# A change to a kernel

A Trainium2 kernel in raw Bass. Each change is traced through the code before it is run; then its result is given, and at the end why.

## The inputs

From the reference program:

~~~python
D_MODEL = 1024
BATCH = 1
SEQ = 512
DEPTH = 2
DEC_BATCH = 8
DEC_SEQ = 4
PAST_LEN = 2048
PAGE_SIZE = 128
N_EVEN = (DEPTH + 1) // 2
N_ODD = DEPTH // 2
D_SCONV = D_MODEL // 2
SCONV_W = 3
RET_HEADS = 4
RET_DK = (D_MODEL // 2) // RET_HEADS
RET_DV = RET_DK
RET_CHUNK = 128
ROPE_BASE = 10000.0
NSA_HEADS = 16
NSA_KV = 4
NSA_GROUP = NSA_HEADS // NSA_KV
NSA_DH = D_MODEL // NSA_HEADS
CMP_LEN = 32
CMP_STRIDE = 16
CMP_HIDDEN = 2 * NSA_DH
SLC_BLOCK = 64
SLC_TOPN = 16
WINDOW = 512
Q_BLOCK = 128
D_FF = 256 * ((8 * D_MODEL // 3 + 255) // 256)
FFN_W = 3
ALPHA = (2.0 * DEPTH) ** 0.25
BETA = (8.0 * DEPTH) ** -0.25
LN_EPS = 1e-5
NEG_INF = -1e30
FORCE_BONUS = 1e4
EVEN_SPLITS = [D_SCONV, D_SCONV, D_SCONV, RET_HEADS * RET_DK, RET_HEADS * RET_DK, RET_HEADS * RET_DV, RET_HEADS * RET_DV]
D_IN_EVEN = sum(EVEN_SPLITS)
D_MIX_EVEN = D_SCONV + RET_HEADS * RET_DV
ODD_SPLITS = [NSA_HEADS * NSA_DH] + [NSA_KV * NSA_DH] * 6 + [3 * NSA_HEADS]
~~~

The reference program's inputs, by name, type and shape:

~~~text
x_prompt: float32 [1, 512, 1024]
x_sample: float32 [8, 4, 1024]
state_sconv: float32 [1, 8, 2, 512]
state_ret: float32 [1, 8, 4, 128, 128]
cache_cmp_k: float32 [1, 160, 128, 4, 64]
cache_cmp_v: float32 [1, 160, 128, 4, 64]
cache_slc_k: float32 [1, 160, 128, 4, 64]
cache_slc_v: float32 [1, 160, 128, 4, 64]
cache_win_k: float32 [1, 8, 512, 4, 64]
cache_win_v: float32 [1, 8, 512, 4, 64]
state_ffn_conv: float32 [2, 8, 2, 2816]
page_table: int32 [8, 16]
w_in_even: float32 [1, 1024, 3584]
sconv_w: float32 [1, 3, 512]
sconv_b: float32 [1, 512]
ret_gn_g: float32 [1, 512]
w_out_even: float32 [1, 1024, 1024]
w_in_odd: float32 [1, 1024, 2608]
cmp_pe: float32 [1, 2, 32, 64]
cmp_w1: float32 [1, 2, 2048, 128]
cmp_w2: float32 [1, 2, 128, 64]
w_out_odd: float32 [1, 1024, 1024]
ln_mix_g: float32 [2, 1024]
ln_mix_b: float32 [2, 1024]
ffn_w_up: float32 [2, 1024, 5632]
ffn_conv_w: float32 [2, 3, 2816]
ffn_conv_b: float32 [2, 2816]
ffn_w_down: float32 [2, 2816, 1024]
ln_ffn_g: float32 [2, 1024]
ln_ffn_b: float32 [2, 1024]
~~~

## The kernel

This version passes the check below. Parts that the changes do not touch are left out, as marked.

~~~python
from contextlib import ExitStack
import numpy as np
import concourse.bass as bass
from concourse import mybir
F32 = mybir.dt.float32
F32R = mybir.dt.float32r
I32 = mybir.dt.int32
ALU = mybir.AluOpType
ACT = mybir.ActivationFunctionType
AX = mybir.AxisListType
MAP = 53080
D = 1024
SEQ, NB, NT = 512, 8, 4
NS = NB * NT
T = SEQ + NS
HT = T // 2
KC = D // 128
# ... lines 18 to 20 left out
PAST, PAGE = 2048, 128
NPG = PAST // PAGE
# ... lines 23 to 30 left out
ALPHA = 4.0 ** 0.25
# ... lines 32 to 45 left out
        self.sem, self.n = sem, len(names)
        self.index = {name: k for k, name in enumerate(names)}
    def at(self, name, r=0):
        return r * self.n + (self.index[name] + 1)
def layout_consts():
# ... lines 51 to 88 left out
    pair, b2, tt = t // 8, t // 4 % 2, t % 4
# ... lines 90 to 103 left out
KEEP = ["ident", "mean_d", "causal", "cmp_mask", "cmp_valid", "head_of_row", "token_of_row", "heads_sum",
# ... lines 105 to 107 left out
def build(nc, A):
    ctx = ExitStack()
    with ctx:
        def sem(name):
            return ctx.enter_context(nc.semaphore(name))
        ptab = ctx.enter_context(nc.sbuf_tensor("ptab", [1, NB * NPG], I32))
        ps = ctx.enter_context(nc.psum_tensor("ps", [128, 8, 512], F32))
        map_at = (nc.sbuf_base + 31) // 32 * 32
        WG = KC * 48
        BIG_AT = 2 * KC * T
        RING_AT = BIG_AT + 28 * T
        SLOTS_AT = RING_AT + 8 * 1024
        GATES_AT = SLOTS_AT + 4 * 4096
        REST_AT = GATES_AT + 2 * WG
        def place(name, start, end, dtype):
            return start, end, nc.alloc_sbuf_tensor_at(name, [128, end - start], dtype, offset=map_at + 4 * start)
        F = [place("big", BIG_AT, RING_AT, F32), place("ring", RING_AT, SLOTS_AT, F32), place("slots", SLOTS_AT, GATES_AT, F32),
             place("gates_w", GATES_AT, GATES_AT + WG, F32), place("rest", REST_AT, MAP, F32)]
# ... lines 126 to 131 stand in the diff
            return t[:, at - start:at - start + n]
        def alloc(n, base=None):
            b = top if base is None else base
            b[0] += n
            return span(F, b[0] - n, n)
        def as_f32(v):
            return v.bitcast(F32)
        def by_chunk(v, k):
            return v.rearrange("p (k t) -> p k t", k=k)
        xhs, xls = (by_chunk(span(R, k * KC * T, KC * T), KC) for k in range(2))
        big, bigs = (by_chunk(span(v, BIG_AT, 28 * T), 28) for v in (F, R))
        split = span(R, RING_AT, 4 * 1024).rearrange("p (s h n) -> p s h n", s=2, h=2)
        raw_at = RING_AT + 4 * 1024
        raw = [span(F, raw_at + (3 - s) * 1024, 1024) for s in range(4)]
        slots = span(F, SLOTS_AT, 4 * 4096).rearrange("p (s n) -> p s n", s=4)
        wg = span(F, GATES_AT, WG)
        wg_l, wg_h = (by_chunk(span(R, GATES_AT + k * WG, WG), KC) for k in range(2))
        y_at = GATES_AT - KC * T
        y = by_chunk(span(F, y_at, KC * T), KC)
# ... lines 151 to 156 stand in the diff
        K = {}
        at = 0
        for k in KEEP:
# ... lines 160 to 165 stand in the diff
        for k, n in VECS:
            K[k] = vec_all[:, at:at + n]
            at += n
# ... lines 169 to 171 left out
        e = [SLOTS_AT]
# ... lines 173 to 175 left out
        at = 0
# ... lines 177 to 182 left out
        rope_t = alloc(T, e)
# ... lines 184 to 215 left out
        ln_first, ln_shift_sum, ln_shift, ln_z01, ln_w = (
            sem(n) for n in ("ln_first", "ln_shift_sum", "ln_shift", "ln_z01", "ln_w"))
# ... lines 218 to 223 left out
        def half(v):
            return v.rearrange("p (h t) -> p h t", h=2)
# ... lines 226 to 228 left out
        def feed(eng, part, name, take, gap=None):
# ... lines 230 to 253 left out
        def pset(s):
            return ps[:, 2 * s:2 * s + 2, 0:HT]
        rope_pe = sem("rope_pe")
        RD = Steps(sem("rope_dve"), ["sin", "cos", "add"])
# ... lines 258 to 333 left out
        slot_in = [sem(f"slot_in{s}") for s in range(4)]
        kv_store = sem("kv_store")
        NP = Steps(sem("prep_pe"), ["gate", "gT", "grow", "V0", "V1", "V2", "V3", "F", "k1", "v1", "k2", "v2"])
        NA = Steps(sem("prep_act"), ["sig", "V0", "V2", "C", "Bk", "hk", "Bv", "hv"])
        ND = Steps(sem("prep_dve"), ["C", "X", "gtok", "gm", "grow", "V1", "V3", "F", "ca0", "cb0", "prek", "ca1", "cb1", "prev", "kcc", "vcc"])
# ... lines 339 to 350 left out
        half_of = [slice(0, 64), slice(64, 128)]
        q_in, out_free = sem("q_in"), sem("out_free")
        XP = Steps(sem("smp_pe"), ["ck0", "ck1", "k20", "k21", "sc", "cv0", "J", "v20", "ss0", "ss1", "ws", "cv1",
                                   "tc", "ts0", "ts1", "tw", "ts2", "ts3", "v21", "pv0", "pv1", "po"])
        XD = Steps(sem("smp_dve"), ["pre0", "pre1", "kc0", "kc1", "cmx", "crc", "cp", "pre2", "pj", "im", "sc1", "sc2",
                                    "eq", "tri", "r1", "gt", "r2", "rk", "mk", "cf", "pg", "vc0", "sv", "sf", "smx",
# ... lines 357 to 359 left out
        XQ = sem("qb_ready")
        win_in = sem("win_in")
# ... lines 362 to 367 stand in the diff
                                                               skip_runtime_bounds_check_because="a page table holds pages")
            for g, v in enumerate(pages):
                eng.dma_start(slots[:, slot, (first + g) * 256:(first + g + 1) * 256],
                              A[cache][bass.ds(v, 1), :, :].rearrange("a p n -> (a p) n")).then_inc(landed or slot_in[slot], 16)
        def key_pages(sp, r, last):
            def after(name):
                sp.wait_ge(XP.sem, XP.at(name, r))
                sp.sem_inc(turn, 1)
# ... lines 376 to 378 left out
            if not last:
                after("ss0")
                load_pages(sp, "cmp_k", 0, r, 0, ahead=1)
            after("cv1")
            load_pages(sp, "slc_v", 3, r, 1, 0, NPG // 2, landed=half_in)
            if not last:
                load_pages(sp, "cmp_k", 1, r, 1, ahead=1)
        def feed_in1(eng, part, take):
# ... lines 387 to 406 left out
        def NSA_PE(pe, product):
# ... lines 408 to 493 left out
            def o(R, u, i, gp):
# ... lines 495 to 505 left out
                if br:
                    blocks = slice(32 * i, 32 * i + 32)
# ... lines 508 to 511 left out
            def two_rounds(i, last):
                for gp in range(2):
                    end = last and gp == 1
                    R = i * 2 + gp
                    for u in U:
                        if u < 6:
                            s(R, u + 2, gp)
                        elif not end:
                            s(R, u + 2, 1 - gp)
                        t(R, u)
# ... lines 522 to 527 stand in the diff
            s(0, 1, 0)
            for h in range(2):
                pe.wait_ge(CD.sem, CD.at(f"mul{h}"))
                for q2 in range(2):
                    for g2 in range(2):
                        for gp in range(2):
                            tile = q2 * 4 + g2 * 2 + gp
                            mm = pe.transpose(ps[:, 4 + 2 * h + tile // 4, tile % 4 * 128:tile % 4 * 128 + 128],
                                              prob_c[:, h, g2, q2, 4 * gp:4 * gp + 4, :].rearrange("p x n -> p (x n)"), K["ident"])
                mm.then_inc(cmp_t, 1)
            pe.wait_ge(cmp_copy, 2)
            for i in range(4):
# ... lines 540 to 559 stand in the diff
                    pe.wait_ge(XA.sem, XA.at(f"h{b}", r))
                    hg = hid_s[b].rearrange("p (g h n) -> p g h n", g=2, h=2)
                    for g2 in range(2):
                        mm = pe.matmul(ps[64 * g2:64 * g2 + 64, 4, b * 256:b * 256 + 254].rearrange("p (g n) -> p g n", g=2),
# ... lines 564 to 577 stand in the diff
                    pe.wait_ge(XA.sem, XA.at(f"h{2 + b}", r))
                    for g in range(4):
                        mm = pe.matmul(ps[0:NCMP, 5, b * 256 + g * 64:b * 256 + g * 64 + 64], hid_s[b][:, g * 128:g * 128 + NCMP],
                                       w2[:, 1, :], start=True, stop=True)
                    mm.then_inc(XP.sem, 1)
                for b in range(2):
                    pe.wait_ge(slot_in[b], 256 * (2 + 2 * r))
                pages = [slots[:, b, :].rearrange("p (pg g n) -> p pg g n", pg=NPG, g=2) for b in range(2)]
                for t in (2, 3, 0, 1):
# ... lines 587 to 589 left out
                    for g in range(2):
                        for b in range(2):
                            pe.matmul(ps[64 * b:64 * b + 64, t, :].rearrange("p (pg n) -> p pg n", pg=4), qb[:, b, g, :],
# ... lines 593 to 612 left out
                pe.wait_ge(XD.sem, XD.at("pg", r))
                pe.transpose(ps[0:NCMP, 6, 256:384], pc[:, 0:NCMP], K["ident"]).then_inc(XP.sem, 1)
                pe.wait_ge(XD.sem, XD.at("sP", r))
                for q in range(4):
                    if q == 2:
# ... lines 618 to 620 left out
                        pe.transpose(ps[0:32, 4, 128:256], sc_w[:, 512:544], K["ident"]).then_inc(XP.sem, 1)
# ... lines 622 to 645 left out
                pe.wait_ge(slot_in[2], 256 * (2 + 2 * r))
                pe.wait_ge(slot_in[3], 384 * r + 384)
# ... lines 648 to 662 left out
            product("out1", lambda k: (bigs[:, ATT_H + k, :], bigs[:, ATT_L + k, :]), lambda k: pe.wait_ge(att_lo, 1 + k // 4), shift=2)
        def NSA_ACT(act, take, hi):
# ... lines 665 to 667 left out
            for t in (0, 2):
                act.wait_ge(NP.sem, NP.at(f"V{t}"))
                act.activation(v_nat_p[:, :, t, :], ps[:, t, :].rearrange("p (v n) -> p v n", v=2), ACT.Copy).then_inc(NA.sem, 1)
# ... lines 671 to 683 left out
            def q_copy(row, gp):
                act.activation(q_st[gp].unsqueeze(1), big[:, bass.ds(row, 1), 0:SEQ], ACT.Copy).then_inc(q_in, 1)
# ... lines 686 to 695 left out
            def ta(R, u):
# ... lines 697 to 699 left out
                act.activation(pt_b[u % 2][:, 0:8, :].rearrange("p (k t) n -> p k (t n)", k=2)[:, :, 0:n], ps[:, 5:7, 0:n],
                               ACT.Copy).then_inc(UN.sem["ta"], 1)
            def round_(i, gp, last):
                R = i * 2 + gp
                if gp == 0:
                    q_copy(i + 4, 1)
                elif not last:
                    q_copy(i + 1, 0)
                for u in U:
# ... lines 709 to 714 stand in the diff
            act.wait_ge(ND.sem, ND.at("vcc"))
            q_copy(0, 0)
            act.sem_inc(out_free, 1)
            act.sem_inc(UN.sem["ta"], LEAD["ta"])
# ... lines 719 to 722 left out
            for h in range(2):
                act.wait_ge(cmp_t, h + 1)
                act.activation(pt_cmp[:, 8 * h:8 * h + 8, :].rearrange("p (k t) n -> p k (t n)", k=2),
                               ps[:, 4 + 2 * h:6 + 2 * h, :], ACT.Copy).then_inc(cmp_copy, 1)
            e(0, 0)
            with act.Fori(0, 3) as i:
                round_(i, 0, False)
# ... lines 730 to 754 stand in the diff
                act.wait_ge(XP.sem, XP.at("tw", r))
                act.activation(pt4(4), ps[:, 5, :], ACT.Copy)
                act.activation(pt_fw[0:32, :], ps[0:32, 4, 128:256], ACT.Copy).then_inc(XA.sem, 1)
                act.wait_ge(XP.sem, XP.at("ts2", r))
                act.activation(pt4(2), ps[:, 2, :], ACT.Copy).then_inc(XA.sem, 1)
                act.wait_ge(XP.sem, XP.at("ts3", r))
                act.activation(pt4(3), ps[:, 3, :], ACT.Copy)
                act.activation(pt_fs[0:32, :], ps[0:32, 6, 384:512], ACT.Copy).then_inc(XA.sem, 1)
            with act.Fori(0, 4) as r:
                pair(r)
# ... lines 765 to 767 left out
            for u in range(2):
                act.activation(bigs[:, ATT_H + 4 * u:ATT_H + 4 * u + 4, :], big[:, 4 * u:4 * u + 4, :], ACT.Copy).then_inc(att_hi, 1)
            hi(PB["out1"] + 1, 1, PB["out1"] // 4 + 1)
        def NSA_DVE(ve, take, lo):
# ... lines 772 to 794 left out
            ve.tensor_reduce(growv, grow_m, AX.X, ALU.add).then_inc(ND.sem, 1)
# ... lines 796 to 798 left out
            ve.wait_ge(NP.sem, NP.at("F"))
            ve.tensor_copy(fresh_v[0:32, :, :], ps[0:32, 4, :].rearrange("p (v n) -> p v n", v=2)).then_inc(ND.sem, 1)
            ve.wait_ge(cmp_zero, 2)
            for v in range(2):
# ... lines 803 to 806 left out
                ve.tensor_tensor(cb, cb, ps[:, b0 + 1, 129:130], ALU.add).then_inc(ND.sem, 1)
# ... lines 808 to 810 left out
                ve.tensor_tensor(hid_p[:, :, 0:31], ps[:, (6, 0)[v], 0:128].rearrange("p (g n) -> p g n", g=4)[:, :, 0:31],
                                 bs_p[:, :, 1:32], ALU.add).then_inc(ND.sem, 1)
# ... lines 813 to 817 left out
            for h in range(2):
# ... lines 819 to 825 left out
                ve.tensor_tensor(rows_c[:, h, :, :], rows_c[:, h, :, :], nmax_c[:, h, :].unsqueeze(2).to_broadcast([128, 32, 32]),
                                 ALU.add).then_inc(CD.sem, 1)
# ... lines 828 to 836 left out
            def a(R, u):
# ... lines 838 to 841 left out
                ve.tensor_tensor(d, d, K["causal"].unsqueeze(1).to_broadcast([128, 2, 128]), ALU.add).then_inc(UN.sem["dm"], 1)
                UN.done(ve, "dm", R, u)
                ve.tensor_reduce(nmax[:, br, :], ps[:, 2 * br:2 * br + 2, 0:n], AX.X, ALU.max, negate=True).then_inc(UN.sem["mx"], 1)
            def b(i, gp, u):
                R = i * 2 + gp
# ... lines 847 to 851 left out
                ve.tensor_tensor(fac[:, br, :].unsqueeze(1), fac[:, br, :].unsqueeze(1),
                                 gtok[:, qt, bass.ds(i + 4 * gp, 1), 2 * br:2 * br + 2], ALU.mult).then_inc(UN.sem["fa"], 1)
# ... lines 854 to 858 left out
            def round_(i, gp, last):
                R = i * 2 + gp
                for u in U:
# ... lines 862 to 875 stand in the diff
                    if c >= 2:
                        ve.wait_ge(XP.sem, XP.at(f"k2{b}", r))
                    ve.tensor_tensor(hid_s[b].rearrange("p (g n) -> p g n", g=4)[:, :, 0:NCMP],
                                     ps[:, 2 * b, :].rearrange("p (g n) -> p g n", g=4)[:, :, 0:NCMP],
                                     bs_s[b].rearrange("p (g n) -> p g n", g=4)[:, :, 1:NC], ALU.add).then_inc(XD.sem, 1)
# ... lines 881 to 896 stand in the diff
                step("im", ve.tensor_reduce(score, pj[:, 0:132].rearrange("p (m n) -> p m n", n=4), AX.X, ALU.add))
                step("sc1", ve.tensor_tensor(score, score, pj[:, 4:136].rearrange("p (m n) -> p m n", n=4)[:, :, 0], ALU.add))
                step("sc2", ve.tensor_tensor(score, score, K["bonus"], ALU.add))
# ... lines 900 to 903 left out
                step("r1", ve.tensor_reduce(rank_a, cmpx, AX.X, ALU.add))
                step("gt", ve.tensor_tensor(cmpx, other, own, ALU.is_gt))
                step("r2", ve.tensor_reduce(rank_b, cmpx, AX.X, ALU.add))
                step("rk", ve.tensor_tensor(rank_a, rank_a, rank_b, ALU.add))
                step("mk", ve.tensor_scalar(rank_a, rank_a, TOPN - 0.5, NEG, ALU.is_gt, ALU.mult))
                step("cf", ve.tensor_copy(s_fac[:, 0:1].unsqueeze(1), growv[:, 0:1, bass.ds(r, 1)]))
                ve.tensor_scalar(pc[:, 0:NCMP], pc[:, 0:NCMP], s_fac[:, 0:1], None, ALU.mult).then_inc(XD.sem, 1)
# ... lines 911 to 916 stand in the diff
                                 ps[:, 0:4, :].rearrange("p k (m n) -> p (k m) n", n=64),
                                 rank_a[:, 0:32].unsqueeze(2).to_broadcast([128, 32, 64]), ALU.add).then_inc(XD.sem, 1)
# ... lines 919 to 924 stand in the diff
                step("wf", ve.tensor_tensor(sc_w[:, 512:544].unsqueeze(1), ps[:, 7, 256:288].unsqueeze(1), fm, ALU.add))
                ve.tensor_reduce(s_nm[:, 2:3], sc_w, AX.X, ALU.max, negate=True).then_inc(XD.sem, 1)
                for k, (name, buf) in enumerate((("s", sc_s), ("w", sc_w))):
                    f = s_fac[:, 1 + k:2 + k]
                    ve.wait_ge(XA.sem, XA.at(name + "e", r))
# ... lines 930 to 940 stand in the diff
                src = ps[:, 7, 256:512].rearrange("p (G b g h j t) -> p G b g h j t", G=2, b=2, g=2, h=2, j=4)
                for g in range(2):
                    for h in range(2):
# ... lines 944 to 951 stand in the diff
                ve.tensor_tensor(bigs[:, ATT_L + 4 * u:ATT_L + 4 * u + 4, :], big[:, 4 * u:4 * u + 4, :],
                                 as_f32(bigs[:, ATT_H + 4 * u:ATT_H + 4 * u + 4, :]), ALU.subtract).then_inc(att_lo, 1)
            lo(PB["out1"] + 1, 1, None)
        def NSA_POOL(po, stores, hist_store):
            po.wait_ge(ln_x, 16)
            po.dma_start(w1, A["w1"]).then_inc(w1_in, 16)
# ... lines 958 to 964 left out
            po.wait_ge(ND.sem, ND.at("F"))
# ... lines 966 to 973 left out
            po.sem_inc(smp_zero, 1)
            def pair(r):
                prev = not (isinstance(r, int) and r == 0)
                if prev:
                    po.wait_ge(XP.sem, XP.at("pv1", r - 1))
                    po.wait_ge(win_out, 128 * r)
                for g in range(2):
                    for h in range(2):
                        src = big[64 * h:64 * h + 64, 4 * g:4 * g + 4, bass.ds(SEQ + r * 8, 8)].rearrange("p j (b t) -> p b j t", b=2)
                        c0 = g * 32 + h * 16
                        op = po.tensor_copy(qb[64 * h:64 * h + 64, :, g, c0:c0 + 16].rearrange("p b (j t) -> p b j t", j=4), src)
                op.then_inc(XQ, 1)
                for b in range(2):
                    load_pages(po, "cmp_v", 2 + b, r, b)
                for b in range(2):
                    po.dma_start(win_k[:, b, :, :], A["win_k"][bass.ds(r * 2 + b, 1), :, :, :].rearrange("a p g n -> (a p) g n")).then_inc(win_in, 16)
                    for q in range(2):
                        po.dma_start(big[:, 12 + 2 * b + q, 0:512].rearrange("p (t n) -> p t n", t=2),
                                     A["win_v"][bass.ds(r * 2 + b, 1), 2 * q:2 * q + 2, :, :].rearrange("a t p n -> p (a t) n")).then_inc(win_in, 16)
                def selected(b):
                    po.wait_ge(XP.sem, XP.at(f"cv{b}", r))
                    po.sem_inc(turn_v, 1)
                    load_pages(po, "slc_v", 2 + b, r, b, (0, NPG // 2)[b], (NPG, NPG // 2)[b])
                selected(0)
                po.wait_ge(win_in, 96 * (r + 1))
                po.sem_inc(turn_v, 1)
                for b in range(2):
                    po.dma_start(A["o_win_k"][bass.ds(r * 2 + b, 1), :, :, 0:W - NT].rearrange("a p g n -> (a p) g n"),
                                 win_k[:, b, :, NT:W]).then_inc(win_out, 16)
                    ov = A["o_win_v"][bass.ds(r * 2 + b, 1), :, :]
                    wv = big[:, 12 + 2 * b:14 + 2 * b, 0:512]
                    po.dma_start(ov[:, 0:124, :].rearrange("a p n -> (a p) n"), wv[NT:128, 0, 0:256]).then_inc(win_out, 16)
                    po.dma_start(ov[:, 124:252, :].rearrange("a p n -> (a p) n"), wv[:, 0, 256:512]).then_inc(win_out, 16)
                    po.dma_start(ov[:, 252:508, :].rearrange("a (t p) n -> p (a t) n", t=2),
                                 wv[:, 1, :].rearrange("p (t n) -> p t n", t=2)).then_inc(win_out, 16)
                selected(1)
# ... lines 1010 to 1017 left out
        def _(sp):
# ... lines 1019 to 1022 left out
            def stream(name, first=False):
                w = A["w_" + name]
                count = dict((g[0], g[1]) for g in GEMMS)[name]
                if name.startswith("down"):
                    with sp.Fori(0, 2) as i:
                        for q in range(12):
                            m, part = q // 3, q % 3
# ... lines 1030 to 1059 left out
            sp.wait_ge(out_done, 16 * (KC // 2))
        @block.tensor
        def _(pe):
# ... lines 1063 to 1073 left out
            def product(name, rhs, ready=None, gap=None, shift=None):
                count = dict((g[0], g[1]) for g in GEMMS)[name]
                if name.startswith("down"):
                    layer = int(name[-1])
                    for i in range(2):
                        for q in range(12):
                            m, part = q // 3, q % 3
# ... lines 1081 to 1181 left out
            def sample_outputs_gap():
# ... lines 1183 to 1185 left out
                for h in range(RH):
# ... lines 1187 to 1189 left out
                    for b in range(NB):
                        cs = slice(h * 32 + b * NT, h * 32 + b * NT + NT)
# ... lines 1192 to 1205 left out
                        pe.wait_ge(RD.sem, RD.at("add", 7))
# ... lines 1207 to 1255 left out
        def _(act):
# ... lines 1257 to 1331 left out
            def norm(r, name):
                pp = 3 if name.startswith("down") else 1
                shift, delta = ln_row(r, 3), ln_row(r, 0)
# ... lines 1335 to 1405 left out
        def _(ve):
            def lo(n, s, turn, size=1024):
                ve.wait_ge(w_hi, n + 1)
                ve.tensor_tensor(split[:, s % 2, 1, 0:size], raw[s][:, 0:size], as_f32(split[:, s % 2, 0, 0:size]),
                                 ALU.subtract).then_inc(w_lo, 1)
            def take_odd(name, i, s, scale=None):
                ve.wait_ge(pieces, PB[name] + i * 4 + (s + 1))
                dst = big[:, bass.ds(i * 4 + s, 1), :].rearrange("p a (h t) -> p (a h) t", h=2)
                if scale is None:
                    ve.tensor_copy(dst, pset(1)).then_inc(freed[1], 1)
                else:
                    ve.tensor_scalar(dst, pset(1), scale, None, ALU.mult).then_inc(freed[1], 1)
            lo(0, 0, 1)
            for k in range(KC):
                ve.wait_ge(x0_hi, k + 1)
                ve.tensor_tensor(xls[:, k, :], big[:, 20 + k, :], as_f32(xhs[:, k, :]), ALU.subtract).then_inc(x0_lo, 1)
# ... lines 1422 to 1426 left out
            def rope_gap(n):
                ve.wait_ge(rope_pe, n + 1)
                if n:
                    ve.wait_ge(RD.sem, RD.at("add", n - 1))
# ... lines 1431 to 1434 left out
                ve.tensor_tensor(big[:, n, :], big[:, n, :], rope_t, ALU.add).then_inc(RD.sem, 1)
# ... lines 1436 to 1464 left out
            def retention_gap(g):
# ... lines 1466 to 1472 left out
                elif g < 12:
                    if g == 4:
                        ve.wait_ge(RD.sem, RD.at("add", 7))
# ... lines 1476 to 1488 left out
            def new_states(h):
                for u in range(2):
# ... lines 1491 to 1493 left out
                    ve.scalar_tensor_tensor(out=st, in0=st, scalar=float(gam4[h]),
                                            in1=ps[:, (2 * h + u) % 2, :].rearrange("p (b e) -> p b e", b=4),
                                            op0=ALU.mult, op1=ALU.add).then_inc(st_s, 1)
# ... lines 1497 to 1499 left out
            ve.tensor_tensor(bigs[:, MIX_L[0]:MIX_L[3] + 1, :], big[:, HZ:HZ + 4, :], as_f32(bigs[:, MIX_H:MIX_H + 4, :]),
                             ALU.subtract).then_inc(mix_lo, 1)
            ve.wait_ge(wg_hi, 1)
            ve.tensor_tensor(wg_l.rearrange("p k n -> p (k n)"), wg, as_f32(wg_h.rearrange("p k n -> p (k n)")), ALU.subtract).then_inc(wg_lo, 1)
            def head_lo(h):
                ve.wait_ge(mix_hi, 2 + h)
                ve.tensor_tensor(bigs[:, MIX_L[4 + h], :], big[:, QZ + h, :], as_f32(bigs[:, MIX_H + 4 + h, :]),
                                 ALU.subtract).then_inc(mix_lo, 1)
            def gn_center(h):
                o = big[:, QZ + h, :]
                ve.wait_ge(GN["mean"], h + 1)
                ve.tensor_tensor(half(o), half(o), ps[:, 4:6, 0:HT], ALU.subtract).then_inc(GN["cen"], 1)
# ... lines 1512 to 1534 left out
            head_lo(RH - 1)
            def norm(r, name):
                pp = 3 if name.startswith("down") else 1
                shift = ln_row(r, 3)
                def first_rows(m):
                    ve.wait_ge(pieces, PB[name] + (m + 1) * pp)
# ... lines 1541 to 1549 stand in the diff
                    ve.scalar_tensor_tensor(out=y[:, m, :], in0=as_f32(xhs[:, m, :]), scalar=float(ALPHA), in1=y[:, m, :],
                                            op0=ALU.mult, op1=ALU.add).then_inc(ln_w, 1)
                for n in range(8 * pp):
# ... lines 1553 to 1559 left out
                    else:
                        ve.wait_ge(pieces, PB[name] + (m + 1) * pp)
                        ve.wait_ge(ln_w, 12 * r + 2 * (m - 2) + 2)
                        ve.tensor_tensor(half(y[:, m, :]), half(y[:, m, :]), pset(m % 2), ALU.add).then_inc(freed[m % 2], 1)
                    if m == 1:
                        ve.wait_ge(ln_shift, r + 1)
                        ve.wait_ge(ln_first, 2 * r + 2)
                        for k in range(2):
                            ve.tensor_tensor(y[:, k, :], y[:, k, :], shift, ALU.subtract).then_inc(ln_z01, 1)
# ... lines 1569 to 1572 left out
                ve.tensor_tensor(half(ln_row(r, 1)), ps[:, 6:8, 0:HT], half(shift), ALU.subtract).then_inc(ln_v, 1)
# ... lines 1574 to 1576 left out
                for m in range(KC + 1):
                    if m < KC:
                        if m < CEN_POOL:
                            ve.wait_ge(ln_cen_pool, CEN_POOL * r + m + 1)
                        else:
                            ve.wait_ge(ln_cen, (KC - CEN_POOL) * r + m - CEN_POOL + 1)
                        ve.scalar_tensor_tensor(out=y[:, m, :], in0=y[:, m, :], scalar=K["ln_g"][:, 8 * r + m:8 * r + m + 1],
                                                in1=ln_row(r, 1), op0=ALU.mult, op1=ALU.mult).then_inc(ln_nrm, 1)
                    if m and r < 3:
                        ve.wait_ge(ln_hi, 8 * r + m)
                        ve.scalar_tensor_tensor(out=xls[:, m - 1, :], in0=y[:, m - 1, :], scalar=K["ln_b"][:, 8 * r + m - 1:8 * r + m],
                                                in1=as_f32(xhs[:, m - 1, :]), op0=ALU.add, op1=ALU.subtract).then_inc(ln_x, 1)
                    if CEN_POOL <= m + 2 < KC:
                        ve.wait_ge(ln_delta, r + 1)
                        ve.tensor_tensor(y[:, m + 2, :], y[:, m + 2, :], ln_row(r, 0), ALU.subtract).then_inc(ln_cen, 1)
                if r < 3:
                    lo(*next_piece(name, 8 * pp - 1))
            def ffn(layer):
# ... lines 1595 to 1597 left out
                def row(jb, u, peeled):
# ... lines 1599 to 1606 left out
                    ve.tensor_scalar(c, a[:, 0:CO], w[:, 0:1], w[:, 3:4], ALU.mult, ALU.add).then_inc(fd.sem, 1)
                    for q in (1, 2):
                        ve.wait_ge(fd.sem, fd.at(f"c{q - 1}", j + base))
                        ve.scalar_tensor_tensor(out=c, in0=a[:, q:q + CO], scalar=w[:, q:q + 1], in1=c,
                                                op0=ALU.mult, op1=ALU.add).then_inc(fd.sem, 1)
# ... lines 1612 to 1615 left out
                    ve.tensor_tensor(half(h), half(ffn_g[:, u, :]), pset(1), ALU.mult).then_inc(freed[1], 1)
                    ve.wait_ge(hid_hi, j + base + 1)
                    ve.tensor_tensor(hid_l[:, bass.ds(j, 1), :], h.unsqueeze(1), as_f32(bigs[:, bass.ds(j, 1), :]),
                                     ALU.subtract).then_inc(hid_lo, 1)
# ... lines 1620 to 1634 left out
        def _(po):
# ... lines 1636 to 1642 left out
            for c in range(4):
# ... lines 1644 to 1653 left out
                po.tensor_scalar(conv_c[:, 0:CO], conv_u[:, 0:CO], sw[:, c, 0:1], sw[:, c, 3:4], ALU.mult, ALU.add).then_inc(ya.sem, 1)
                for q in (1, 2):
                    po.tensor_scalar(conv_d, conv_u[:, q:q + CO], sw[:, c, q:q + 1], None, ALU.mult).then_inc(ya.sem, 1)
                    po.wait_ge(ya.sem, ya.at(f"t{q}", c))
                    po.tensor_tensor(conv_c[:, 0:CO], conv_c[:, 0:CO], conv_d, ALU.add).then_inc(ya.sem, 1)
# ... lines 1659 to 1740 left out
def kernel(**inputs):
    import concourse.bacc as bacc
    from concourse.bass_utils import run_bass_kernel_spmd
    I = {k: np.asarray(v) for k, v in inputs.items()}
# ... lines 1745 to 1796 left out
    R = run_bass_kernel_spmd(nc, [arrays], core_ids=[0]).results[0]
    R = {n: np.asarray(R["out_" + n]) for n in OUTS}
    yT = R["o_x"].transpose(2, 1, 0).reshape(T, D)
    def conv_states(v, n):
        rows = v.transpose(2, 1, 0).reshape(18, n)
# ... lines 1802 to 1815 left out
~~~

## The check

Each version is built for the chip and then run in the instruction-level simulator with its race detector on. The run must end, and the outputs must be finite and agree with the reference within bounds. A version can fail by a data race, a semaphore race, a deadlock, NaN or inf, wrong values, a read of memory that it has not written, or a refusal by the build. The simulator fills memory that was never written with NaN and refuses most reads of bytes that still belong to an earlier tile. The race detector takes semaphore waits and drains, with what follows from them, as order. Queue order serves between TensorE's matmuls and transposes, except in the row-tile case below; on another engine it does not order a compute instruction's write after an earlier compute instruction's read, whatever the distance. It also counts as data races, when nothing orders them, two engines on one PSUM bank and 32-partition quadrant, reads included; two matmuls from different row tiles of one tiling mode into one bank and quadrant; and two Pool instructions in which different Q7 cores both read or both write the same 16 partitions, the cores being counted from each operand's start partition. A wait on an engine's compute instruction covers its earlier compute instructions. Most reads of SBUF or PSUM bytes last written under another tensor's name are refused, padding included.

## Change 1, to the kernel above

~~~diff
--- before.py
+++ after.py
@@ -126,6 +126,10 @@
         R = [place("x_parts", 0, BIG_AT, F32R), place("big_parts", BIG_AT, RING_AT, F32R),
              place("piece_parts", RING_AT, RING_AT + 4 * 1024, F32R), place("hidden_parts", SLOTS_AT, SLOTS_AT + FC * T, F32R),
              place("gates_w_low", GATES_AT, GATES_AT + WG, F32R), place("gates_w_high", GATES_AT + WG, REST_AT, F32R)]
+        chunk_at = [RING_AT + 7 * 1024, RING_AT + 7 * 1024 + 512, GATES_AT, REST_AT + 2 * 64 + 2 * 128]
+        chunk_hi = [place(f"chunk_hi{k}", at, at + 512, F32R)[2] for k, at in enumerate(chunk_at)]
+        slots_low = place("slots_low", SLOTS_AT, GATES_AT, F32R)[2]
+        x_sum = place("x_sum", 0, KC * T, F32)[2]
         top = [REST_AT]
         def span(regions, at, n):
             start, _, t = next(v for v in regions if v[0] <= at and at + n <= v[1])
@@ -151,6 +155,10 @@
         hid_l = by_chunk(span(R, SLOTS_AT, FC * T), FC)
         assert SLOTS_AT + FC * T <= y_at
         w1 = span(F, BIG_AT + 20 * T, 4096).rearrange("p (v n) -> p v n", v=2)
+        w1_h, w1_l = (span(R, at, 4096).rearrange("p (v n) -> p v n", v=2) for at in (KC * T, BIG_AT + 20 * T))
+        w1_pieces, w1_h_pieces, w1_l_pieces = (v.rearrange("p v (k n) -> p (v k) n", n=512) for v in (w1, w1_h, w1_l))
+        x_rows = by_chunk(x_sum, KC)
+        chunk_hi = [v.rearrange("p (pg n) -> p pg n", n=32) for v in chunk_hi]
         w2 = alloc(2 * 64).rearrange("p (v n) -> p v n", v=2)
         keep_w = sum(CONSTS[k].shape[1] for k in KEEP)
         keep_all = alloc(keep_w)
@@ -160,6 +168,7 @@
             n = CONSTS[k].shape[1]
             K[k] = keep_all[:, at:at + n]
             at += n
+        assert KEEP[:6] == ["ident", "mean_d", "causal", "cmp_mask", "cmp_valid", "head_of_row"]
         vec_w = sum(n for _, n in VECS)
         vec_all = alloc(vec_w)
         at = 0
@@ -362,6 +371,12 @@
         win_out = sem("win_out")
         smp_zero = sem("smp_zero")
         half_in = sem("half_in")
+        x_whole, w1_hi, w1_lo = sem("x_whole"), sem("w1_hi"), sem("w1_lo")
+        chunk_high, chunk_low, chunk_free = sem("chunk_high"), sem("chunk_low"), sem("chunk_free")
+        CHUNKS = {"ck0": 0, "ck1": 8, "cv0": 16, "cv1": 24}
+        def chunk_rows(v, name):
+            sl = CHUNKS[name] // 8
+            return v.rearrange("p (s n) -> p s n", s=4)[:, sl, :].rearrange("p (pg c n) -> p c pg n", pg=NPG, c=8)
         def load_pages(eng, cache, slot, r, b, first=0, count=NPG, ahead=0, landed=None):
             _, pages = nc.values_load_multi_w_load_instructions(ptab[0:1, bass.ds(r * 32 + (32 * ahead + b * NPG + first), count)],
                                                                engines=(eng.engine,), min_val=0, max_val=NPHYS - 1,
@@ -522,6 +537,7 @@
                         if u:
                             o(R, u - 1, i, gp)
                     o(R, 7, i, gp)
+            pe.sem_inc(chunk_free, 4)
             pe.sem_inc(UN.sem["o"], LEAD["o"])
             pe.sem_inc(UN.sem["t"], LEAD["t"])
             s(0, 0, 0)
@@ -540,20 +556,27 @@
                 two_rounds(i, i == 3)
             def pair(r):
                 prev = not (isinstance(r, int) and r == 0)
-                def compress(v, b, parts=(0, 1)):
-                    sl = 2 * v + b
-                    if 0 in parts:
-                        pe.wait_ge(slot_in[sl], 384 * r + 256 if sl == 3 else 256 * (1 + 2 * r))
-                    rows = slots[:, sl, :].rearrange("p (pg c g n) -> p pg c g n", pg=NPG, c=8, g=4)
-                    for part in parts:
-                        dst = ps[:, 2 * b + part, :].rearrange("p (g pg n) -> p pg g n", g=4, pg=NPG)
-                        for c in range(8):
-                            mm = pe.matmul(dst, w1[:, v, (part * 8 + c) * 128:(part * 8 + c + 1) * 128], rows[:, :, c, :, :],
-                                           start=c == 0, stop=c == 7)
-                    if 1 in parts:
+                def compress(v, b, cs=range(8)):
+                    name = ("ck0", "ck1", "cv0", "cv1")[2 * v + b]
+                    dst = [ps[:, 2 * b + part, :].rearrange("p (g pg n) -> p pg g n", g=4, pg=NPG) for part in range(2)]
+                    for c in cs:
+                        n = 32 * r + (CHUNKS[name] + c + 1)
+                        high = chunk_hi[c % 4].rearrange("p pg (g n) -> p pg g n", g=4)
+                        low = chunk_rows(slots_low, name)[:, c, :, :].rearrange("p pg (g n) -> p pg g n", g=4)
+                        wc = [slice((part * 8 + c) * 128, (part * 8 + c + 1) * 128) for part in range(2)]
+                        pe.wait_ge(chunk_high, n)
+                        for part in range(2):
+                            pe.matmul(dst[part], w1_h[:, v, wc[part]], high, start=c == 0, stop=False)
+                            mm = pe.matmul(dst[part], w1_l[:, v, wc[part]], high, start=False, stop=False)
+                        mm.then_inc(chunk_free, 1)
+                        pe.wait_ge(chunk_low, n)
+                        for part in range(2):
+                            mm = pe.matmul(dst[part], w1_h[:, v, wc[part]], low, start=False, stop=c == 7)
+                    if 7 in cs:
                         mm.then_inc(XP.sem, 1)
                 if not prev:
                     pe.wait_ge(smp_zero, 3)
+                    pe.wait_ge(w1_lo, 8)
                 for b in range(2):
                     compress(0, b)
                 for b in range(2):
@@ -564,14 +587,15 @@
                                        w2[:, 0, :], hg[:, :, g2, 0:NCMP], start=True, stop=True)
                     mm.then_inc(XP.sem, 1)
                     if b == 0:
-                        compress(1, 0, (0,))
+                        compress(1, 0, range(4))
+                compress(1, 0, range(4, 6))
                 pe.wait_ge(XQ, 1 + r)
                 pe.wait_ge(XD.sem, XD.at("kc1", r))
                 for b in range(2):
                     for g in range(2):
                         mm = pe.matmul(ps[64 * b:64 * b + 64, 6, 0:NCMP], qb[:, b, g, :], kcc[:, b, g, 0:NCMP], start=g == 0, stop=g == 1)
                 mm.then_inc(XP.sem, 1)
-                compress(1, 0, (1,))
+                compress(1, 0, range(6, 8))
                 pe.wait_ge(XD.sem, XD.at("cp", r))
                 pe.matmul(ps[:, 6, 128:128 + NCMP], K["heads_sum"], pc[:, 0:NCMP], start=True, stop=True).then_inc(XP.sem, 1)
                 def values(b):
@@ -709,6 +733,9 @@
                     if not last or u < 7:
                         e(R, u + 1)
                     ta(R, u)
+                    if u == 3:
+                        act.wait_ge(x_whole, R + 1)
+                        act.activation(w1_h_pieces[:, bass.ds(R, 1), :], w1_pieces[:, bass.ds(R, 1), :], ACT.Copy).then_inc(w1_hi, 1)
                 UN.done(act, "o", R, 7)
                 act.sem_inc(turn_a, 1)
                 act.activation(big[:, bass.ds(i + 4 * gp, 1), 0:SEQ], ps[:, 7, :].unsqueeze(1), ACT.Copy).then_inc(out_free, 1)
@@ -730,25 +757,45 @@
                 round_(i, 1, False)
             round_(3, 0, False)
             round_(3, 1, True)
+            def high(r, name, *cs):
+                sl = CHUNKS[name] // 8
+                rows = chunk_rows(span(F, SLOTS_AT, 4 * 4096), name)
+                for c in cs:
+                    if c == 0:
+                        act.wait_ge(slot_in[sl], 384 * r + 256 if sl == 3 else 256 * (1 + 2 * r))
+                    act.wait_ge(chunk_free, 32 * r + (CHUNKS[name] + c + 1))
+                    act.activation(chunk_hi[c % 4], rows[:, c, :, :], ACT.Copy).then_inc(chunk_high, 1)
             def pair(r):
-                def first(c):
+                def first(c, between=()):
                     b = c % 2
                     act.wait_ge(XP.sem, XP.at(("ck0", "ck1", "cv0", "cv1")[c], r))
                     if c >= 2:
                         act.wait_ge(XD.sem, XD.at(f"pre{c - 2}", r))
                     act.activation(bs_s[b], ps[:, 2 * b + 1, :], ACT.Identity, bias=cbias[:, c // 2:c // 2 + 1]).then_inc(XA.sem, 1)
+                    if between:
+                        high(r, *between)
                     act.wait_ge(XD.sem, XD.at(f"pre{c}", r))
                     h = hid_s[b].rearrange("p (g n) -> p g n", g=4)[:, :, 0:NCMP]
                     act.activation(h, h, ACT.Gelu_apprx_tanh).then_inc(XA.sem, 1)
-                first(0)
+                high(r, "ck0", *range(8))
+                high(r, "ck1", 0, 1, 2, 3)
+                first(0, ("ck1", 4, 5))
+                high(r, "ck1", 6, 7)
+                high(r, "cv0", 0, 1, 2, 3)
                 first(1)
+                high(r, "cv0", 4, 5, 6, 7)
+                high(r, "cv1", 0, 1)
                 act.wait_ge(XD.sem, XD.at("cmx", r))
                 act.activation(pc[:, 0:NCMP], ps[:, 6, 0:NCMP], ACT.Exp, bias=s_nm[:, 0:1], accum_out=s_sum[:, 0:1]).then_inc(XA.sem, 1)
+                high(r, "cv1", 2, 3)
                 first(2)
+                high(r, "cv1", 4, 5)
                 act.wait_ge(XD.sem, XD.at("smx", r))
                 act.activation(sc_s, sc_s, ACT.Exp, bias=s_nm[:, 1:2], accum_out=s_sum[:, 1:2]).then_inc(XA.sem, 1)
+                high(r, "cv1", 6)
                 act.wait_ge(XD.sem, XD.at("wmx", r))
                 act.activation(sc_w, sc_w, ACT.Exp, bias=s_nm[:, 2:3], accum_out=s_sum[:, 2:3]).then_inc(XA.sem, 1)
+                high(r, "cv1", 7)
                 first(3)
                 act.wait_ge(XP.sem, XP.at("tc", r))
                 act.activation(pt_c[0:NCMP, :], ps[0:NCMP, 6, 256:384], ACT.Copy).then_inc(XA.sem, 1)
@@ -862,14 +909,29 @@
                     b(i, gp, u)
                     if not last or u < 6:
                         a(R, u + 2)
+                ve.wait_ge(w1_hi, R + 1)
+                ve.tensor_tensor(w1_l_pieces[:, bass.ds(R, 1), :], w1_pieces[:, bass.ds(R, 1), :],
+                                 as_f32(w1_h_pieces)[:, bass.ds(R, 1), :], ALU.subtract).then_inc(w1_lo, 1)
+                if not last:
+                    whole_row(R + 1)
+            def whole_row(m):
+                ve.tensor_tensor(x_rows[:, bass.ds(m, 1), :], as_f32(xhs)[:, bass.ds(m, 1), :], as_f32(xls)[:, bass.ds(m, 1), :],
+                                 ALU.add).then_inc(x_whole, 1)
+            def low(r, name, *cs):
+                low_rows, rows = chunk_rows(slots_low, name), chunk_rows(span(F, SLOTS_AT, 4 * 4096), name)
+                for c in cs:
+                    ve.wait_ge(chunk_high, 32 * r + (CHUNKS[name] + c + 1))
+                    ve.tensor_tensor(low_rows[:, c, :, :], rows[:, c, :, :], as_f32(chunk_hi[c % 4]), ALU.subtract).then_inc(chunk_low, 1)
             a(0, 0)
             a(0, 1)
+            whole_row(0)
             with ve.Fori(0, 3) as i:
                 round_(i, 0, False)
                 round_(i, 1, False)
             round_(3, 0, False)
             round_(3, 1, True)
-            def pair(r):
+            low(0, "ck0", 0, 1, 2, 3)
+            def pair(r, last):
                 def pre(c):
                     b = c % 2
                     ve.wait_ge(XA.sem, XA.at(f"B{c}", r))
@@ -881,16 +943,24 @@
                 def step(name, op):
                     op.then_inc(XD.sem, 1)
                     ve.wait_ge(XD.sem, XD.at(name, r))
+                low(r, "ck0", 4, 5, 6, 7)
+                low(r, "ck1", 0, 1, 2, 3)
                 pre(0)
+                low(r, "ck1", 4, 5, 6, 7)
+                low(r, "cv0", 0, 1, 2, 3)
                 pre(1)
+                low(r, "cv0", 4, 5)
                 for b in range(2):
                     ve.wait_ge(XP.sem, XP.at("k21", r))
                     ve.tensor_copy(kcc[:, b, :, 0:NCMP], ps[:, 4, b * 256:b * 256 + 254].rearrange("p (g n) -> p g n", g=2)).then_inc(XD.sem, 1)
+                low(r, "cv0", 6, 7)
+                low(r, "cv1", 0)
                 ve.wait_ge(XP.sem, XP.at("sc", r))
                 ve.tensor_reduce(s_nm[:, 0:1], ps[:, 6, 0:NCMP], AX.X, ALU.max, negate=True).then_inc(XD.sem, 1)
                 ve.wait_ge(XA.sem, XA.at("ce", r))
                 step("crc", ve.reciprocal(s_fac[:, 0:1], s_sum[:, 0:1]))
                 ve.tensor_scalar(pc[:, 0:NCMP], pc[:, 0:NCMP], s_fac[:, 0:1], None, ALU.mult).then_inc(XD.sem, 1)
+                low(r, "cv1", 1, 2)
                 pre(2)
                 ve.wait_ge(XP.sem, XP.at("J", r))
                 step("pj", ve.tensor_copy(pj[:, 1:1 + NCMP], ps[:, 6, 128:128 + NCMP]))
@@ -911,6 +981,7 @@
                 def values(b):
                     ve.wait_ge(XP.sem, XP.at(f"v2{b}", r))
                     ve.tensor_copy(vcc[0:NCMP, b, :], ps[0:NCMP, 5, b * 256:b * 256 + 256]).then_inc(XD.sem, 1)
+                low(r, "cv1", 3)
                 values(0)
                 ve.wait_ge(XP.sem, XP.at("ss1", r))
                 ve.tensor_tensor(sc_s[:, 0:2048].rearrange("p (m n) -> p m n", n=64),
@@ -919,6 +990,7 @@
                 fm = K["fresh_mask"].rearrange("p (w t) -> p w t", w=4)[:, bass.ds(r, 1), :]
                 step("sf", ve.tensor_tensor(sc_s[:, 2048:2080].unsqueeze(1), ps[:, 4, 0:32].unsqueeze(1), fm, ALU.add))
                 ve.tensor_reduce(s_nm[:, 1:2], sc_s, AX.X, ALU.max, negate=True).then_inc(XD.sem, 1)
+                low(r, "cv1", 4, 5)
                 ve.wait_ge(XP.sem, XP.at("ws", r))
                 ve.tensor_tensor(sc_w[:, 0:32], ps[:, 5, 0:32], K["win_mask"], ALU.add)
                 ve.tensor_copy(sc_w[:, 32:512], ps[:, 5, 32:512]).then_inc(XD.sem, 1)
@@ -930,11 +1002,14 @@
                     step(name + "rc", ve.reciprocal(f, s_sum[:, 1 + k:2 + k]))
                     step(name + "fa", ve.tensor_tensor(f.unsqueeze(1), f.unsqueeze(1), growv[:, 1 + k:2 + k, bass.ds(r, 1)], ALU.mult))
                     ve.tensor_scalar(buf, buf, f, None, ALU.mult).then_inc(XD.sem, 1)
+                    low(r, "cv1", 6 + k)
                 pre(3)
                 for q in range(2):
                     ve.wait_ge(XP.sem, XP.at(f"ts{q}", r))
                     ve.tensor_copy(pt4(q), ps[:, q, :]).then_inc(XD.sem, 1)
                 values(1)
+                if not last:
+                    low(r + 1, "ck0", 0, 1, 2, 3)
                 ve.wait_ge(XP.sem, XP.at("pv1", r))
                 ve.tensor_copy(sc_w[:, 0:256], ps[:, 7, 0:256]).then_inc(XD.sem, 1)
                 ve.wait_ge(XP.sem, XP.at("po", r))
@@ -944,8 +1019,9 @@
                         dst = big[64 * h:64 * h + 64, 4 * g:4 * g + 4, bass.ds(SEQ + r * 8, 8)]
                         op = ve.tensor_copy(dst.rearrange("p j (b t) -> p b j t", b=2), src[64 * h:64 * h + 64, g, :, g, h, :, :])
                 op.then_inc(XD.sem, 1)
-            with ve.Fori(0, 4) as r:
-                pair(r)
+            with ve.Fori(0, 3) as r:
+                pair(r, False)
+            pair(3, True)
             lo(PB["out1"], 0, None)
             for u in range(2):
                 ve.wait_ge(att_hi, u + 1)
@@ -1541,9 +1617,18 @@
                     ve.scalar_tensor_tensor(out=half(y[:, m, :]), in0=half(as_f32(xhs[:, m, :])), scalar=float(ALPHA), in1=pset(m),
                                             op0=ALU.mult, op1=ALU.add).then_inc(freed[m], 1)
                     ve.wait_ge(freed[m], SB[name] + 1)
+                    if r == 2:
+                        ve.sem_inc(ln_first, 1)
+                        return
                     ve.scalar_tensor_tensor(out=y[:, m, :], in0=as_f32(xls[:, m, :]), scalar=float(ALPHA), in1=y[:, m, :],
                                             op0=ALU.mult, op1=ALU.add).then_inc(ln_first, 1)
                 def shifted(m):
+                    if r == 2:
+                        ve.scalar_tensor_tensor(out=y[:, m, :], in0=as_f32(xhs[:, m, :]), scalar=float(ALPHA), in1=shift,
+                                                op0=ALU.mult, op1=ALU.subtract).then_inc(ln_w, 1)
+                        ve.wait_ge(ln_w, 12 * r + 2 * (m - 2) + 1)
+                        ve.sem_inc(ln_w, 1)
+                        return
                     ve.scalar_tensor_tensor(out=y[:, m, :], in0=as_f32(xls[:, m, :]), scalar=float(ALPHA), in1=shift,
                                             op0=ALU.mult, op1=ALU.subtract).then_inc(ln_w, 1)
                     ve.wait_ge(ln_w, 12 * r + 2 * (m - 2) + 1)
~~~

### Trace

**Step 1. Hunks in order.**
1. Layout: `chunk_hi0..3` (F32R, 512 columns each) over the ring, the gates area and "rest"; `slots_low` (F32R) over the four slots; `x_sum` (F32) over 0..KC*T.
2. Views: `w1_h`, `w1_l` (F32R) at KC*T and at w1's own place, in pieces of 512; `x_rows`.
3. An assert on the first six names of `KEEP`.
4. Semaphores `x_whole`, `w1_hi`, `w1_lo`, `chunk_high`, `chunk_low`, `chunk_free`; helper `chunk_rows`.
5. PE: `pe.sem_inc(chunk_free, 4)`.
6. PE `compress`: per chunk three products for each of two parts, into banks 2b and 2b+1, under the chunk semaphores; a wait on `w1_lo` 8.
7. PE: cv0 cut into 0..3, 4..5 and 6..7.
8. ACT round: one `w1_h` piece per round.
9. ACT pair: `high`, interleaved with the old work.
10. DVE round: one `w1_l` piece per round, and one `whole_row` in each round but the last.
11. DVE pair: `low`, interleaved; the loop is peeled into 3 + 1.
12. DVE norm: r == 2 drops the xls term.

**Step 2. Addresses.** T = 544, KC*T = 4352, BIG_AT = 8704, RING_AT = 23936, SLOTS_AT = 32128, GATES_AT = 48512, WG = 384, REST_AT = 49280. Chunk 0 is 31104..31616 and chunk 1 is 31616..32128: together they are `raw[0]`. Chunk 2 is 48512..49024, inside the gates' 768 columns. Chunk 3 starts at 49664, which is w2 (128) plus two constants of 128, so it begins at `causal` if those two are 128 wide. The widths of the constants after it are in lines left out. No new space is taken, so there is no sum to form.

**Step 3. The w1 pieces against the x rows.** Does a `w1_h` piece land on xls bytes not yet summed? Piece R covers 4352+512R..4352+512(R+1); xls row R ends at 4352+544(R+1). ACT waits `x_whole, R + 1`, so rows 0..R are summed. R = 0: piece ends 4864, row 0 ends 4896. R = 3: 6400 against 6528. R = 7: 8448 against 8704. Row R+1, read next by `whole_row(R + 1)`, starts at 4352+544(R+1), past the piece. DVE waits `w1_hi, R + 1` before the in-place subtraction. PE waits `w1_lo` 8, which eight rounds give. These counts hold.

**Step 4. Shapes and operands.** A slot is 4096 = 16 pages × 8 chunks × 32, so `chunk_rows(...)[:, c]` is [128, 16, 32], the same as `chunk_hi[c % 4]`. Each matmul moves 512 columns into one bank, all operands F32R. ACT writes SBUF from SBUF; DVE subtracts two full-partition SBUF inputs in place. Both inputs start at partition 0, so the quadrant warning does not apply. The first product has `start=c == 0` for each part's own bank, and the low product closes the group at c == 7.

**Step 5. Opening cv0 in both banks early.** Previously part 1 (bank 1) waited until after sc. Now `compress(1, 0, range(4))` follows the wait on `h0`. ACT issues B0 (which reads bank 1) before h0, and h0 follows `pre0` (which reads bank 0). A wait on h0 therefore covers both readers. No bank conflict here.

**Step 6. Who frees a chunk buffer?** The lines are:
- ACT: `act.wait_ge(chunk_free, 32 * r + (CHUNKS[name] + c + 1))`, then writes `chunk_hi[c % 4]` and increments `chunk_high`.
- PE: `pe.wait_ge(chunk_high, n)`, four matmuls on `high`, `mm.then_inc(chunk_free, 1)`, and only then `pe.wait_ge(chunk_low, n)`.
- DVE: `ve.wait_ge(chunk_high, n)`, then `tensor_tensor(low_rows, rows, as_f32(chunk_hi[c % 4]), subtract)` and `chunk_low`.

Each buffer thus has two readers, PE and DVE. Does the free count cover both? Count r = 0, ck0. `chunk_free` starts at 4, so c = 0..3 (targets 1..4) go at once. For c = 4 the target is 5: PE's four high products on chunk 0 must have finished. At that increment PE has not yet waited on `chunk_low` 1. PE's earlier waits are `smp_zero`, `w1_lo` 8 and `chunk_high` 1, all satisfied before or independently of DVE's `low(0, "ck0", 0)`.

ACT then writes chunk 4 into `chunk_hi[0]`, while DVE's read of `chunk_hi[0]` for chunk 0 may still be running. Is ACT held by anything else? In `high(r, "ck0", *range(8))` the only other wait is on `slot_in[0]` at c == 0, a DMA. Its previous waits belong to the prompt rounds. Nothing on ACT waits for `chunk_low` or any DVE step between chunk 0 and chunk 4.

**Step 7. Middle and last trips.** For chunk i the target i+1 means 4+(i−3): highs of chunks 0..i−4 are done, and lows only up to i−5 have been waited for by PE. The buffer being overwritten belongs to chunk i−4, exactly one short. For r = 1, ck1 c = 2 (i = 42, target 43): highs through 38, lows through 37, and buffer 2 was chunk 38's. For the last, i = 127, the same arithmetic leaves low 123 uncovered by the free count. Some trips are ordered by other waits, but ck0 c = 4..7 is not. This is a write after a read on two engines with no order: a data race on `chunk_hi`. The Trainium skill's overview says engines run in parallel and synchronise only through semaphores.

**Step 8. Deadlock.** ACT's B0 needs ck0, which needs lows 0..7; DVE does those and ck1 0..3 before `pre(0)`. ACT issues ck1 4, 5 before waiting on `pre0`, and ck1 6, 7 after the Gelu. At a pair's end, DVE's `low(r + 1, "ck0", 0..3)` needs ACT past ts3, which in `XP` precedes v21, already waited for by `values(1)`. No cycle shows at these points.

**Step 9. The x sum read back.** `x_rows` writes 0..4352 under `x_sum`. In norm at r == 2, `first_rows` and `shifted` still read `as_f32(xhs[:, m, :])`, a view of `x_parts`. Those bytes were last written under `x_sum`, so the read meets the refusal on another tensor's name. That comes after all four pairs.

**Step 10. raw[0].** Whether SP loads out1's first piece there before the last chunk is done is in left-out lines; nothing rests on it.

**Step 11. Weighing.** Two faults stand. The unordered ACT write against DVE's read of `chunk_hi[0]` is met first, in the first pair at chunk 4 of ck0, and no schedule gives it an ordering edge. The xhs read under the wrong name is later, in the norm after out1. The forecast is a data race on the chunk buffers.

Verdict before the run: it fails with a data race (chance of passing: 4 in 100).

### Result

The version failed with a data race.

~~~text
RaceCondition: Single-core race (core 0)
WRITE(chunk_hi0_60) without proper synchronization with prior op READ(chunk_hi0_60) which is DVE instruction #889, but this WRITE is only synchronized with DVE instructions through #888.
Prior Instruction I-12872 : DVE TensorTensor wait:S[chunk_high]>=1 out=[dt.float32r@slots_low_64_set:[[16384, 128], [256, 16], [1, 32]]] in=[dt.float32@slots_51_set:[[16384, 128], [256, 16], [1, 32]], dt.float32@chunk_hi0_60_set:[[512, 128], [1, 512]]] op=AluOpType.subtract  update:S[chunk_low]++1
Current Instruction I-10865 : ACT Activation wait:S[chunk_free]>=R[Activation_tmp_10862] out=[dt.float32r@chunk_hi0_60_set:[[512, 128], [1, 512]]] in=[dt.float32@slots_51_set+128:[[16384, 128], [256, 16], [1, 32]], 0, 1, 0] func=ActivationFunctionType.Copy  update:S[chunk_high]++1
~~~

## Trying a fix

Steps 6 and 7 found this: DVE #889 is I-12872, the subtraction reading `chunk_hi0` for ck0 chunk 0 and giving `chunk_low`; ACT's I-10865 overwrites the buffer after `chunk_free` alone, covering DVE only through #888. The free count must follow that read. Step 9's read of `xhs` is mended too.

~~~diff
--- before.py
+++ after.py
@@ -566,9 +566,9 @@
                         wc = [slice((part * 8 + c) * 128, (part * 8 + c + 1) * 128) for part in range(2)]
                         pe.wait_ge(chunk_high, n)
+                        pe.wait_ge(chunk_low, n)
                         for part in range(2):
                             pe.matmul(dst[part], w1_h[:, v, wc[part]], high, start=c == 0, stop=False)
                             mm = pe.matmul(dst[part], w1_l[:, v, wc[part]], high, start=False, stop=False)
                         mm.then_inc(chunk_free, 1)
-                        pe.wait_ge(chunk_low, n)
                         for part in range(2):
                             mm = pe.matmul(dst[part], w1_h[:, v, wc[part]], low, start=False, stop=c == 7)
@@ -1615,5 +1615,5 @@
                 def first_rows(m):
                     ve.wait_ge(pieces, PB[name] + (m + 1) * pp)
-                    ve.scalar_tensor_tensor(out=half(y[:, m, :]), in0=half(as_f32(xhs[:, m, :])), scalar=float(ALPHA), in1=pset(m),
+                    ve.scalar_tensor_tensor(out=half(y[:, m, :]), in0=half(x_rows[:, m, :] if r == 2 else as_f32(xhs[:, m, :])), scalar=float(ALPHA), in1=pset(m),
                                             op0=ALU.mult, op1=ALU.add).then_inc(freed[m], 1)
                     ve.wait_ge(freed[m], SB[name] + 1)
@@ -1625,5 +1625,5 @@
                 def shifted(m):
                     if r == 2:
-                        ve.scalar_tensor_tensor(out=y[:, m, :], in0=as_f32(xhs[:, m, :]), scalar=float(ALPHA), in1=shift,
+                        ve.scalar_tensor_tensor(out=y[:, m, :], in0=x_rows[:, m, :], scalar=float(ALPHA), in1=shift,
                                                 op0=ALU.mult, op1=ALU.subtract).then_inc(ln_w, 1)
                         ve.wait_ge(ln_w, 12 * r + 2 * (m - 2) + 1)
~~~

PE now waits for chunk i's low before the high products that free its buffer, so ACT's later overwrite follows both readers. No count changes. ACT's chunk i now needs DVE's low i-4; in the printed order each such low comes before any DVE wait on later ACT work, so no cycle shows. The norm reads `x_sum` under its own name. Left-out readers of `xhs`, the first out1 load into `raw[0]` and the constants' widths remain risks. Chance of passing: 77 in 100.

The patched version passed the check.

The run confirms that the release now follows both readers and that the printed waits complete in the simulator; the patched version was not run on a chip. It cures the fault but adds order: the high products of a chunk need no low part, yet PE now waits for `chunk_low` before issuing them, giving up their overlap with DVE's subtraction. The words "The free count must follow that read" are too strict: ACT could keep the old free count and also wait on `chunk_low` for the chunk four before the one it writes (not run). No run tested the `x_rows` edits alone, so their need is not proven.

## Why change 1 failed

The rule that decides the case is the check's own: on two engines, a write after a read needs a wait that covers the reader. The Trainium skill's architecture overview says that engines meet only through semaphores and calls unsynchronised access to the same memory a real hazard. Before the change no such buffer existed: `compress` fed the slot rows straight to the matmuls. A chip could subtract chunk 4's high part from chunk 0's rows (not run).

The trace in hindsight. Steps 6 and 7 decided it, with the right buffer, reader and chunk; their counts for i = 42 and i = 127 hold. Step 9's `xhs` read was not reached by the failing run, and the patched version no longer makes it in the printed norm lines, so no run shows whether it would have been refused. That r == 2 is the norm after out1 is likely, since the calls are left out. The passing run answers step 8's deadlock doubt for the simulator, under the later release. Step 2's constant widths and step 10's SP order rest on left-out lines; the passing run met no fault there.

To carry over. When a staging buffer gains a second reader on another engine, check that the next write is ordered after every reader, either because the increment that frees the buffer follows them all or because the writer waits for the others itself, and count the first reuse of each buffer.
